# A change to a kernel

A Trainium2 kernel in Tile for eight cores. Each change is traced through the code before it is run; then its result is given, and at the end why.

## The inputs

From the reference program:

~~~python
D_MODEL = 2048
BATCH = 1
SEQ = 512
DEPTH = 1
HEAD_DIM = 128
N_HEADS_A = 8
N_HEADS_B = 8
D_A = N_HEADS_A * HEAD_DIM
D_B = N_HEADS_B * HEAD_DIM
D_MIX = D_A + D_B
Q_RANK = 512
IDX_HEADS = 16
IDX_DIM = 64
TOPK_MAX = 256
N_BUCKETS = 32
MAX_DISTANCE = 128
Q_BLOCK = 128
N_GROUPS = 4
EXPERTS_PER_GROUP = 8
N_EXPERTS = N_GROUPS * EXPERTS_PER_GROUP
EXPERT_TOPK = 2
D_EXPERT = 512
MOE_BLOCK = 128
N_MOD = 6
EPS = 1e-6
IN_COLS = (Q_RANK, HEAD_DIM, HEAD_DIM, IDX_DIM, IDX_HEADS, D_B, D_B, D_B)
D_IN = sum(IN_COLS)
kernel_name = "hymba_dsa_stickbreak_hmoe_layer"
_drawn_inputs = setup_float32
def setup_float32(seed: int = 0) -> dict:
    key = jax.random.key(0)
    ks = jax.random.split(key, 24)
    f = jnp.float32
    nrm = lambda k, shape, s: jax.random.normal(k, shape, f) * s
    L, D = DEPTH, D_MODEL
    return {
        "x": nrm(ks[0], (BATCH, SEQ, D), 1.0),
        "c": nrm(ks[1], (BATCH, D), 1.0),
        "w_mod": nrm(ks[2], (L, D, N_MOD * D), 0.5 * D ** -0.5),
        "b_mod": nrm(ks[3], (L, N_MOD * D), 0.02),
        "ln1_g": 1.0 + nrm(ks[4], (L, D), 0.02),
        "w_in": nrm(ks[5], (L, D, D_IN), D ** -0.5),
        "q_norm_g": 1.0 + nrm(ks[6], (L, Q_RANK), 0.02),
        "w_q_up": nrm(ks[7], (L, Q_RANK, D_A + IDX_HEADS * IDX_DIM), Q_RANK ** -0.5),
        "q_gain": 1.0 + nrm(ks[8], (L, HEAD_DIM), 0.02),
        "k_gain": 1.0 + nrm(ks[9], (L, HEAD_DIM), 0.02),
        "rel_bias": nrm(ks[10], (N_BUCKETS, N_HEADS_A), 0.5),
        "gn_a": 1.0 + nrm(ks[11], (L, D_A), 0.02),
        "gn_b": 1.0 + nrm(ks[12], (L, D_B), 0.02),
        "w_out": nrm(ks[13], (L, D_MIX, D), D_MIX ** -0.5),
        "ln2_g": 1.0 + nrm(ks[14], (L, D), 0.02),
        "router_g": nrm(ks[15], (L, D, N_GROUPS), D ** -0.5),
        "router_e": nrm(ks[16], (L, D, N_EXPERTS), D ** -0.5),
        "w_gate": nrm(ks[17], (L, N_EXPERTS, D, D_EXPERT), D ** -0.5),
        "w_up": nrm(ks[18], (L, N_EXPERTS, D, D_EXPERT), D ** -0.5),
        "w_down": nrm(ks[19], (L, N_EXPERTS, D_EXPERT, D), D_EXPERT ** -0.5),
    }
def setup_float32(seed=0):
    import zlib
    import numpy as np
    out = dict(_drawn_inputs(seed))
    spreads = {}
    factors = {'ln1_g': 4.006,
     'q_norm_g': 4.74,
     'q_gain': 8.0,
     'k_gain': 8.0,
     'gn_a': 8.0,
     'gn_b': 7.873,
     'ln2_g': 4.507}
    for name, (base, spread) in spreads.items():
        noise = np.random.default_rng([zlib.crc32(name.encode()), seed]).standard_normal(out[name].shape)
        drawn = base * np.exp(spread * noise) if base else spread * noise
        out[name] = __import__('jax').numpy.asarray(drawn.astype(out[name].dtype))
    for name, factor in factors.items():
        out[name] = (out[name] * factor).astype(out[name].dtype)
    return out
def setup_inputs():
    return {k: jnp.asarray(v).astype(jnp.bfloat16) for k, v in setup_float32(0).items()}
~~~

## The kernel

This version passes the check below. Parts that the changes do not touch are left out, as marked.

~~~python
import math
from contextlib import ExitStack
import numpy as np
import ml_dtypes
import concourse.bass as bass
from concourse import mybir
F32 = mybir.dt.float32
BF16 = mybir.dt.bfloat16
AF = mybir.ActivationFunctionType
ALU = mybir.AluOpType
AX = mybir.AxisListType
ALL = ("core_a", "core_b", "hbm")
GROUPS = [list(range(8))]
P = 128
NEG = -1.0e30
CAP = 64
# ... lines 17 to 31 left out
def _constants():
# ... lines 33 to 55 left out
    oh = np.zeros((33, 1024), f)
    for j in range(32):
        oh[j] = (bk == j) & (d >= 0)
    oh[32] = np.where(d < 0, NEG, 0.0)
    return f32, b16.astype(ml_dtypes.bfloat16), oh.astype(ml_dtypes.bfloat16)
def kernel(tc, ins, outs):
    nc = tc.nc
    out = outs[0]
    V, A, G, T = nc.vector, nc.scalar, nc.gpsimd, nc.tensor
    pid = nc.partition_id()
    cf, cb, coh = _constants()
    cf_d = nc.inline_tensor(cf, name="cst_f32")
    cb_d = nc.inline_tensor(cb, name="cst_b16")
    coh_d = nc.inline_tensor(coh, name="cst_oh")
    f2_d = nc.dram_tensor("bias_rows", [8, 576], BF16)
    ET = mybir.EngineType
    es = ExitStack()
    with es:
        big = es.enter_context(tc.sbuf_pool(name="big", bufs=6))
        exp_ = es.enter_context(tc.sbuf_pool(name="ex", bufs=2))
        cst = es.enter_context(tc.sbuf_pool(name="cst", bufs=1))
        psum = es.enter_context(tc.psum_pool(name="psum", bufs=8))
        es2 = ExitStack()
        wk = es2.enter_context(tc.sbuf_pool(name="wk", bufs=1))
        es3 = ExitStack()
        es3.enter_context(tc.manual_schedule(engines={ET.PE, ET.Activation, ET.DVE, ET.SP}))
        def bigt(name, shape, dt=BF16):
            return big.tile(shape, dt, name=name, tag="big")
        def ext(name, shape, dt=BF16):
            return exp_.tile(shape, dt, name=name, tag="ex")
        def ps(name="ps"):
            return psum.tile([P, 512], F32, name=name, tag="ps")
        def psb(name="psb"):
            return psum.tile([P, 1024], BF16, name=name, tag="ps")
        def w2(name):
            return wk.tile([P, 512], F32, name=name, tag="w2", bufs=4)
# ... lines 92 to 98 stand in the diff
            tc.add_manual_dep(dma.ins, gate.ins.name, mybir.DependencyInfo(mybir.DependencyClass.Sync, mybir.DependencyReason.DATA), reason="pace the loads")
        def weave(*gens):
            gens = list(gens)
            while gens:
                for g in list(gens):
# ... lines 104 to 157 stand in the diff
        V.memset(oneb[:], 1.0)
        gvec = cst.tile([P, 1], F32, name="gvec")
        V.memset(gvec[:], 1.0)
        def rstd_act(ssq, n, dst):
            A.activation(dst, ssq, AF.Ln, bias=epsb[:dst.shape[0], 0:1], scale=1.0 / n)
            return A.activation(dst, dst, AF.Exp, scale=-0.5)
# ... lines 164 to 173 left out
        def matvec(w, dst, bsl):
            pm = ps("pm")
            for v in range(2):
                for m in range(2):
                    for k in range(16):
                        i = (v * 2 + m) * 2
                        T.matmul(pm[:, i:i + 2], w[:, k, v, m::2], c2[:, k, :], start=(k == 0), stop=(k == 15))
            V.tensor_reduce(dst.rearrange("p v m -> p (v m)"), pm[:, 0:8].rearrange("p (i t) -> p i t", t=2), axis=AX.X, op=ALU.add)
            V.tensor_tensor(dst, dst, bsl, op=ALU.add)
        modo = cst.tile([P, 2, 2], F32, name="modo")
        matvec(wmA, modo[:], bmod[:, 0:2, :])
        modA = cst.tile([P, 8, 4], F32, name="modA")
# ... lines 186 to 191 stand in the diff
        sh = cst.tile([P, 16, 2], BF16, name="sh")
        shv = sh[:].rearrange("p (r m) l -> p r m l", m=2)
        V.tensor_copy(shv[:, :, :, 0], modA[:, :, 0:2])
        V.tensor_tensor(shv[:, :, :, 1], modA[:, :, 0:2], shv[:, :, :, 0], op=ALU.subtract)
        NS = 106
        wsh = wk.tile([P, 16, NS], BF16, name="wsh", tag="wsh")
        pbs = ps("pbs")
        for k in range(16):
            T.matmul(pbs[0:NS, 0:2], wraw[:, k, 0:NS], sh[:, k, :], start=(k == 0), stop=(k == 15))
        for k in range(16):
            A.activation(wsh[:, k, :], wraw[:, k, 0:NS], AF.Copy, scale=A1f[:, k:k + 1])
# ... lines 203 to 232 stand in the diff
        R1 = k2("R1", [P, 512], F32)
        V.tensor_copy(R1[:], pr[:])
        shr = k2("shr", [P, 512], F32)
        V.tensor_tensor(shr[0:NS, :], pps[0:NS, :], R1[0:NS, :], op=ALU.mult)
        V.tensor_scalar(shr[0:NS, :], shr[0:NS, :], bsh[0:NS, 0:1], None, op0=ALU.add)
# ... lines 238 to 240 left out
        gate_e1 = V.scalar_tensor_tensor(shs[0:NS, 1, :], shr[0:NS, :], gvec[0:NS, 0:1], shs[0:NS, 0, :], op0=ALU.mult, op1=ALU.subtract)
# ... lines 242 to 253 left out
        with tc.collective(replica_groups=GROUPS, shared_outs=[cq[:], ki[:], wi[:], ka[:], va[:], sc8[:]], sems=2) as cc:
            s0, s1 = cc.sems
            sh4 = shs[:].rearrange("p l (s t) -> p s l t", s=8)
            inc = 0
            for j in range(4):
                for l in range(2):
                    inc += cc.remote_dma_broadcast_einops(cq[:, j, l], sh4[16 * j:16 * j + 16, :, l], remote_sem=s0, rearrange="R p S t -> S (R p) t")
            for a in range(2):
                inc += cc.remote_dma_broadcast_einops(ki[a * 64:a * 64 + 64], shs[96:104], remote_sem=s0, repeat="R p l f -> S (R p) l f")
            inc += cc.remote_dma_broadcast_einops(wi[:], shr[104:106, :].rearrange("p (s t) -> p s t", s=8), remote_sem=s0, rearrange="R p S t -> S (R p) t")
            inc1 = cc.remote_dma_broadcast_einops(ka[:], shr[64:80, :], remote_sem=s1, repeat="R p f -> S (R p) f")
            inc1 += cc.remote_dma_broadcast_einops(va[:], shs[80:96], remote_sem=s1, repeat="R p l f -> S (R p) l f")
# ... lines 266 to 274 stand in the diff
            for v in range(2):
# ... lines 276 to 320 stand in the diff
        bqk = cst.tile([P, 3], F32, name="bqk")
        ppj = [None] * 3
# ... lines 323 to 334 stand in the diff
            nl = 2 if j < 2 else 1
            for k in ks:
                for l in range(nl):
# ... lines 338 to 348 stand in the diff
                c0 = half * 1024 + (q4 * 4 + c4) * P
                for l in range(2):
                    for j in range(4):
                        T.matmul(pq[:, c4 * 64:(c4 + 1) * 64], wq[:, j, c0:c0 + P], cq[:, j, l, :], start=(j == 0 and l == 0), stop=(j == 3 and l == 1))
            return pq
        qix = wk.tile([P, 2, 8, 64], BF16, name="qix")
        for q4 in range(2):
            pq = qup(1, q4)
            A.copy(qix[:, 0, q4 * 4:q4 * 4 + 4, :].rearrange("p c t -> p (c t)"), pq[:, 0:256])
            sub(pq[:, 0:256], qix[:, 0, q4 * 4:q4 * 4 + 4, :].rearrange("p c t -> p (c t)"), qix[:, 1, q4 * 4:q4 * 4 + 4, :].rearrange("p c t -> p (c t)"))
        pw = ps("pw")
        wi2 = wk.tile([16, 2, 64], F32, name="wi2")
        for a in range(2):
            V.tensor_copy(wi2[:, a, :], wi[:])
        T.matmul(pw[:, 0:16], wi2[:].rearrange("p a t -> p (a t)"), I32[0:16, 0:16], start=True, stop=True)
# ... lines 364 to 370 stand in the diff
        V.tensor_scalar(cmask[:], pcm[:, 0:256], -1.0e29, NEG, op0=ALU.is_lt, op1=ALU.mult)
        acc = cmask
        for cp in range(4):
            for par in range(2):
                px = ps("px")
                pr_ = slice(par * 64, par * 64 + 64)
# ... lines 377 to 381 left out
                                     start=(n_ == 0), stop=(n_ == 2))
                rl = w2("rl")
                A.activation(rl[:], px[:], AF.Relu)
                for h2 in range(2):
                    hd = (2 * cp + h2) * 2 + par
# ... lines 387 to 392 stand in the diff
        thr = cst.tile([P, 1], F32, name="thr")
        gates = {}
        def topk_gen():
            for r in range(16):
                cur = acc if r == 0 else work
                V.max(top[:, r * 8:(r + 1) * 8], cur[:])
                if r < 15:
                    V.match_replace(work[:], top[:, r * 8:(r + 1) * 8], cur[:], -3.0e38)
                yield
            psw = ps("psw")
            T.matmul(psw[:, 0:128], SWAP, top[:], start=True, stop=True)
            mrg = wk.tile([P, 130], F32, name="mrg")
            V.tensor_tensor(mrg[:, 0:127], top[:, 0:127], psw[:, 126::-1], op=ALU.min)
            V.tensor_copy(mrg[:, 127:128], top[:, 127:128])
            V.tensor_copy(mrg[:, 128:129], psw[:, 127:128])
            V.tensor_reduce(thr[:], mrg[:, 0:129], axis=AX.X, op=ALU.max)
            gates["nm"] = V.tensor_scalar(nmh[:], acc[:], thr[:, 0:1], NEG, op0=ALU.is_lt, op1=ALU.mult)
# ... lines 410 to 416 left out
        modB = cst.tile([P, 4, 2], F32, name="modB")
        A2 = cst.tile([P, 2], F32, name="A2")
        s2 = cst.tile([P, 2, 2], BF16, name="s2")
        e3 = cst.tile([P, 38], F32, name="e3")
        xTo = k2("xTo", [P, 2, 512])
        def prep_gen():
            pe8 = ps("pe8")
            T.matmul(pe8[:, 0:64], ONES[0:8, :], sc8[:], start=True, stop=True)
# ... lines 425 to 437 stand in the diff
            yield
            for q4 in range(2):
# ... lines 440 to 446 stand in the diff
                rd = w2("rdq")
                V.scalar_tensor_tensor(rd[:, 0:256].rearrange("p (h t) -> p h t", h=4), pn[:, 0:256].rearrange("p (h t) -> p h t", h=4), 1.0 / 128.0,
                                       epq[:].unsqueeze(1).to_broadcast([P, 4, 64]), op0=ALU.mult, op1=ALU.add)
                A.activation(rd[:, 0:256], rd[:, 0:256], AF.Ln)
                A.activation(rd[:, 0:256], rd[:, 0:256], AF.Exp, scale=-0.5)
                yield
                V.scalar_tensor_tensor(rd[:, 0:256], pq[:, 0:256], g2s[:, 0:1], rd[:, 0:256], op0=ALU.mult, op1=ALU.mult)
                qs_ = slice(q4 * 256, q4 * 256 + 256)
                A.copy(qan[:, 0, qs_], rd[:, 0:256])
                G.tensor_tensor(out=qan[:, 1, qs_], in0=rd[:, 0:256], in1=qan[:, 0, qs_], op=ALU.subtract)
                yield
            pva = psb("pva")
            for l in range(2):
                for i in range(4):
                    T.transpose(pva[:, (l * 4 + i) * P:(l * 4 + i + 1) * P], va[:, l, i * P:(i + 1) * P], I16)
            A.copy(vaT[:].rearrange("p l i d -> p (l i d)"), pva[:])
            yield
        hl = []
        def evac(j):
            t = w2(f"ev{j}")
            if j == 0:
                V.scalar_tensor_tensor(t[:], ppj[j][:], sc, R1[:], op0=ALU.mult, op1=ALU.mult)
            else:
                V.tensor_tensor(t[:], ppj[j][:], R1[:], op=ALU.mult)
            h_, l_ = b1(f"h{j}"), b1(f"l{j}")
            A.activation(h_[:], t[:], AF.Identity, bias=bqk[:, j:j + 1])
            V.scalar_tensor_tensor(l_[:], t[:], bqk[:, j:j + 1], h_[:], op0=ALU.add, op1=ALU.subtract)
            hl.append((h_, l_))
        vbT = k2("vbT", [P, 2, 4, P])
        obs = k2("obs", [P, 2, 512])
# ... lines 477 to 542 stand in the diff
                    T.matmul(pob[:, i * P:512], vbT[:, l, i, :], al[i][:], start=(i == 0 and l == 0), stop=(i == 3 and l == 1))
            V.tensor_copy(gb32[:], gnb[:])
            A.activation(obs[:, 0, :], pob[:], AF.Copy, scale=gb32[:, 0:1])
            sqb = b1("sqb")
            A.activation(sqb[:], pob[:], AF.Square)
            gates["obs"] = V.scalar_tensor_tensor(obs[:, 1, :], pob[:], gb32[:, 0:1], obs[:, 0, :], op0=ALU.mult, op1=ALU.subtract)
# ... lines 549 to 553 left out
        rab = k2("rab", [P, 8, 64], F32)
        rao = wk.tile([P, 64], F32, name="rao")
        sb8 = k2("sb8", [8, 512], F32)
        def soft_gen():
            psa = ps("psa")
            st_ = {}
            def s1(j):
# ... lines 561 to 577 left out
            def s3(j):
                pe, sm = st_[j]
                V.reciprocal(sm[:], sm[:])
                dg = wk.tile([P, P], BF16, name="dg", tag="dg", bufs=2)
                V.tensor_scalar(dg[:], I16, sm[:, 0:1], None, op0=ALU.mult)
                ptt = ps("ptt")
# ... lines 584 to 590 stand in the diff
                poa = ps("poa")
                for i in range(4):
                    for l in range(2):
                        T.matmul(poa[:, 0:P], vaT[:, l, i, :], pT[:, i * P:(i + 1) * P], start=(i == 0 and l == 0), stop=(i == 3 and l == 1))
                og_ = wk.tile([P, 2, 64], F32, name="og_", tag="og_", bufs=2)
                V.tensor_tensor(og_[:], poa[:, 0:P].rearrange("p (h t) -> p h t", h=2), gna[:, 2 * j:2 * j + 2].unsqueeze(2).to_broadcast([P, 2, 64]), op=ALU.mult)
# ... lines 597 to 628 left out
            yield
            s4(3)
            s5(2)
            s5(3)
            yield
            gates["rao"] = rstd_act(psa[:, 0:64], 1024.0, rao[:])
# ... lines 635 to 648 stand in the diff
        V.tensor_copy(e3[:, 0:2], modB[:, 1, :])
        prb = ps("prb")
        for m in range(2):
            for l in range(2):
                T.matmul(prb[:, 0:36], s2[:, m, l:l + 1].to_broadcast([P, P]), rout[:, m, :], start=(m == 0 and l == 0), stop=(m == 1 and l == 1))
# ... lines 654 to 672 stand in the diff
            for m in range(2):
                for h4 in range(4):
                    for l in range(2):
                        o0 = l * 256 + h4 * 64
                        T.matmul(pA[m][:], wo[:, g * 4 + h4, m::2], oag[:, g, :, o0:o0 + 64],
# ... lines 678 to 689 left out
        pB = [ps(f"pB{m}") for m in range(2)]
        for m in range(2):
            for h in range(8):
                for l in range(2):
                    T.matmul(pB[m][:], wo[:, 8 + h, m::2], obg[:, h, l * 512:l * 512 + 512], start=(h == 0 and l == 0), stop=(h == 7 and l == 1))
# ... lines 695 to 701 stand in the diff
            V.scalar_tensor_tensor(t[:], pB[m][:], modB[:, 0, m:m + 1], RB[:], op0=ALU.mult, op1=ALU.mult)
            V.tensor_tensor(x1[:, m, :], x1[:, m, :], t[:], op=ALU.add)
            A.activation(x1h[:, m, :], x1[:, m, :], AF.Copy, scale=A2[:, m:m + 1])
            V.scalar_tensor_tensor(x1l[:, m, :], x1[:, m, :], A2[:, m:m + 1], x1h[:, m, :], op0=ALU.mult, op1=ALU.subtract)
            A.activation(sq2[:, m, :], x1[:, m, :], AF.Square)
            ptr = psb("ptr")
# ... lines 708 to 721 left out
        with tc.collective(replica_groups=GROUPS, shared_outs=[partg[:], h2a[:]], sems=3) as cc:
            i0 = cc.remote_dma_broadcast_einops(partg[:], part[:], remote_sem=cc.sems[0], repeat="R p f -> S p R f")
            im = [cc.remote_dma_broadcast_einops(h2a[:, m], h2r[:, m].rearrange("p b c -> p (b c)"), remote_sem=cc.sems[1 + m], repeat="R p f -> S p R f") for m in range(2)]
            cc.wait_inc(cc.sems[0], i0, acquire=[partg[:]])
            for m in range(2):
                cc.wait_inc(cc.sems[1 + m], im[m], acquire=[h2a[:, m]])
        lgs = cst.tile([P, 148], F32, name="lgs")
        V.tensor_reduce(lgs[:], partg[:].rearrange("p r c -> p c r"), axis=AX.X, op=ALU.add)
        es3.close()
        es2.close()
# ... lines 732 to 738 stand in the diff
            load_expert(bigt, i)
        r2 = cst.tile([P, 4], F32, name="r2")
        rstd_act(lgs[:, 144:148], 2048.0, r2[:])
        lg = wk2.tile([P, 4, 36], F32, name="lg")
        V.tensor_tensor(lg[:], lgs[:, 0:144].rearrange("p (b c) -> p b c", b=4), r2[:].unsqueeze(2).to_broadcast([P, 4, 36]), op=ALU.mult)
        V.tensor_tensor(lg[:], lg[:], rbias[:].unsqueeze(1).to_broadcast([P, 4, 36]), op=ALU.add)
# ... lines 745 to 769 left out
        V.tensor_tensor(den, se, sg, op=ALU.mult)
# ... lines 771 to 795 left out
        rsl = wk2.tile([P, 256], F32, name="rsl")
        A.copy(rsl[:], prs[:, 0:256])
        XT = wk2.tile([P, 16, 256], BF16, name="XT")
        for m in range(2):
            for r in range(8):
                k = r * 2 + m
# ... lines 802 to 808 stand in the diff
        V.tensor_copy(gah[:, :, 0, :], ga[:])
        sub(ga[:], gah[:, :, 0, :], gah[:, :, 1, :])
        ST = wk2.tile([P, 2, 512], BF16, name="ST")
        gsl = wk2.tile([P, 2], F32, name="gsl")
        for pr_ in range(2):
            cs_ = slice(pr_ * 128, pr_ * 128 + 128)
# ... lines 815 to 845 left out
                py = ps("py")
# ... lines 847 to 855 left out
        Y = ext("Y", [P, 2, 8, 512])
# ... lines 857 to 863 left out
        with tc.collective(replica_groups=GROUPS, shared_outs=[Yr[:]], sems=2) as cc:
            inc = [cc.remote_dma_broadcast_einops(Yr[:, m], Y[:, m], remote_sem=cc.sems[m], rearrange="R p S f -> S p R f") for m in range(2)]
            for m in range(2):
                cc.wait_inc(cc.sems[m], inc[m], acquire=[Yr[:, m]])
# ... lines 868 to 881 left out
        with tc.collective(replica_groups=GROUPS, shared_outs=[fin[:]], sems=2) as cc:
            inc = [cc.remote_dma_broadcast_einops(fin[:, g], orf[:, g], remote_sem=cc.sems[g], repeat="R p f -> S p R f") for g in range(2)]
            for g in range(2):
                cc.wait_inc(cc.sems[g], inc[g], acquire=[fin[:, g]])
# ... lines 886 to 888 left out
def x_in_rows(ins, i):
    return ins["x"][0][i * P:(i + 1) * P, :]
~~~

## The check

Each version is built for the chip and then run in the instruction-level simulator with its race detector on. The run must end, and the outputs must be finite and agree with the reference within bounds. A version can fail by a data race, a semaphore race, a deadlock, NaN or inf, wrong values, a read of memory that it has not written, or a refusal by the build. The simulator fills memory that was never written with NaN and refuses most reads of bytes that still belong to an earlier tile. Tile gives a tile its slot at its first write; tiles of one tag take their slots in the order in which the code first writes them, while other ready work may be reordered; a deadlock over slots is found when the kernel is built. The race detector takes semaphore waits and drains, with what follows from them, as order. Queue order serves between TensorE's matmuls and transposes, except in the row-tile case below; on another engine it does not order a compute instruction's write after an earlier compute instruction's read, whatever the distance. It also counts as data races, when nothing orders them, two engines on one PSUM bank and 32-partition quadrant, reads included; two matmuls from different row tiles of one tiling mode into one bank and quadrant; and two Pool instructions in which different Q7 cores both read or both write the same 16 partitions, the cores being counted from each operand's start partition. A wait on an engine's compute instruction covers its earlier compute instructions. Most reads of SBUF or PSUM bytes last written under another tensor's name are refused, padding included.

## Change 1, to the kernel above

~~~diff
--- before.py
+++ after.py
@@ -92,7 +92,7 @@
         def b1(name):
             return wk.tile([P, 512], BF16, name=name, tag="b1", bufs=7)
         def k2(name, shape, dt=BF16):
-            return wk.tile(shape, dt, name=name, tag="k2", bufs=10)
+            return wk.tile(shape, dt, name=name, tag="k2", bufs=9)
         def sub(hi_of, hi, lo):
             return V.tensor_tensor(lo, hi_of, hi, op=ALU.subtract)
         def after(dma, gate):
@@ -104,54 +104,50 @@
                     if next(g, "end") == "end":
                         gens.remove(g)
         A.preload_act_table_set(LNEXP)
-        c_sb = cst.tile([P, 16], BF16, name="c_sb")
-        nc.sync.dma_start(out=c_sb[:], in_=ins["c"][0].rearrange("(p k) -> p k", k=16))
+        def small(name, ap, shape):
+            t = cst.tile(shape, BF16, name=name)
+            nc.sync.dma_start(out=t[:], in_=ap)
+            return t
+        c_sb = small("c_sb", ins["c"][0].rearrange("(p k) -> p k", k=16), [P, 16])
+        xr = bigt("xr", [P, 4, 2048])
+        nc.sync.dma_start(out=xr[:, 0, :], in_=x_in_rows(ins, 0))
         wm = ins["w_mod"][0].rearrange("(p k) c -> p k c", k=16)
         wmA = bigt("wmA", [P, 16, 2, 256])
         for v in range(2):
             nc.sync.dma_start(out=wmA[:, :, v, :], in_=wm[:, :, bass.ds(pid * 256 + v * 2048, 256)])
         own = bass.ds(pid * 256, 256)
+        cbs = small("cbs", cb_d[:, :], [P, 9 * P + CAP])
+        bmod = cst.tile([P, 6, 2], BF16, name="bmod")
+        ln1 = cst.tile([P, 8, 2], BF16, name="ln1")
+        with nc.allow_non_contiguous_dma(reason="small vectors"):
+            nc.sync.dma_start(out=bmod[:], in_=ins["b_mod"][0].rearrange("(v q) -> v q", v=6)[:, own].rearrange("v (p m) -> p v m", m=2))
+            nc.sync.dma_start(out=ln1[:], in_=ins["ln1_g"][0].rearrange("(r p m) -> p r m", r=8, m=2))
+        rel = cst.tile([33, 8], BF16, name="rel")
+        V.memset(rel[:], 1.0)
+        nc.sync.dma_start(out=rel[0:32, :], in_=ins["rel_bias"][:, :])
+        oh = wk.tile([33, 1024], BF16, name="oh", tag="k2", bufs=9)
+        nc.sync.dma_start(out=oh[:], in_=coh_d[:, :])
         wraw = bigt("wraw", [P, 16, 490])
         w_in = ins["w_in"][0].rearrange("(r p m) c -> m p r c", r=8, m=2)
         wrv = wraw[:].rearrange("p (r m) c -> m p r c", m=2)
         for dst, n, base in ((0, 64, 0), (64, 16, 512), (80, 16, 640), (96, 8, 768), (104, 2, 832)):
             for m in range(2):
                 nc.sync.dma_start(out=wrv[m][:, :, dst:dst + n], in_=w_in[m][:, :, bass.ds(pid * n + base, n)])
-        def small(name, ap, shape):
-            t = cst.tile(shape, BF16, name=name)
-            nc.sync.dma_start(out=t[:], in_=ap)
-            return t
-        cbs = cst.tile([P, 9 * P + CAP], BF16, name="cbs")
-        nc.scalar.dma_start(out=cbs[:], in_=cb_d[:, :])
+        for i in range(1, 4):
+            nc.sync.dma_start(out=xr[:, i, :], in_=x_in_rows(ins, i))
         cfs = cst.tile([P, 3 * P], F32, name="cfs")
-        nc.scalar.dma_start(out=cfs[:], in_=cf_d[:, :])
-        bmod = cst.tile([P, 6, 2], BF16, name="bmod")
-        ln1 = cst.tile([P, 8, 2], BF16, name="ln1")
-        with nc.allow_non_contiguous_dma(reason="small vectors"):
-            nc.scalar.dma_start(out=bmod[:], in_=ins["b_mod"][0].rearrange("(v q) -> v q", v=6)[:, own].rearrange("v (p m) -> p v m", m=2))
-            nc.scalar.dma_start(out=ln1[:], in_=ins["ln1_g"][0].rearrange("(r p m) -> p r m", r=8, m=2))
+        nc.sync.dma_start(out=cfs[:], in_=cf_d[:, :])
         I32, SWAP, ONES = (cfs[:, j * P:(j + 1) * P] for j in range(3))
         cm = {n: cbs[:, j * P:(j + 1) * P] for j, n in enumerate(B16)}
         I16, ONES16 = cm["ident"], cm["ones"]
         IOTA = cbs[:, 9 * P:9 * P + CAP]
-        xr = bigt("xr", [P, 4, 2048])
-        for i in range(4):
-            nc.sync.dma_start(out=xr[:, i, :], in_=x_in_rows(ins, i))
         with nc.allow_non_contiguous_dma(reason="small vectors"):
             gq = small("gq", ins["q_norm_g"][0][bass.ds(pid * 64, 64)].rearrange("(p o) -> p o", o=1), [64, 1])
-            rel = cst.tile([33, 8], BF16, name="rel")
-            V.memset(rel[:], 1.0)
-            nc.sync.dma_start(out=rel[0:32, :], in_=ins["rel_bias"][:, :])
-            oh = wk.tile([33, 1024], BF16, name="oh", tag="w2", bufs=4)
-            nc.sync.dma_start(out=oh[:], in_=coh_d[:, :])
-            qgn = small("qgn", ins["q_gain"][0].rearrange("(p o) -> p o", o=1), [P, 1])
-            kgn = small("kgn", ins["k_gain"][0].rearrange("(p o) -> p o", o=1), [P, 1])
+        for m in range(2):
+            nc.sync.dma_start(out=wrv[m][:, :, 106:234], in_=w_in[m][:, :, bass.ds(pid * P + 848, P)])
         wq = bigt("wq", [P, 4, 2048])
         for r in range(8):
             nc.sync.dma_start(out=wq[r * 16:(r + 1) * 16], in_=ins["w_q_up"][0][r * 64:(r + 1) * 64, :].rearrange("(j p) c -> p j c", p=16))
-        for j in range(2):
-            for m in range(2):
-                nc.sync.dma_start(out=wrv[m][:, :, 106 + j * P:106 + (j + 1) * P], in_=w_in[m][:, :, bass.ds(pid * P + (848 + j * 1024), P)])
         epsb = cst.tile([P, 1], F32, name="epsb")
         V.memset(epsb[:], EPS)
         oneb = cst.tile([P, 1], F32, name="oneb")
@@ -186,6 +182,31 @@
         with tc.collective(replica_groups=GROUPS, shared_outs=[modA[:]], sems=1) as cc:
             inc = cc.remote_dma_broadcast_einops(modA[:], modo[:].rearrange("p v m -> p (v m)"), remote_sem=cc.sems[0], repeat="R p f -> S p R f")
             cc.wait_inc(cc.sems[0], inc, acquire=[modA[:]])
+        xT = bigt("xT", [P, 16, 512])
+        ssq = cst.tile([P, 4], F32, name="ssq")
+        rs1 = cst.tile([P, 4], F32, name="rs1")
+        def x_tr(i):
+            for hf in range(2):
+                pt = psb("pxt")
+                for k8 in range(8):
+                    k = hf * 8 + k8
+                    r, m = k // 2, k % 2
+                    T.transpose(pt[:, k8 * P:(k8 + 1) * P], xr[:, i, r * 256 + m:(r + 1) * 256:2], I16)
+                (V.tensor_copy if hf else A.copy)(xT[:, hf * 8:hf * 8 + 8, i * P:(i + 1) * P], pt[:].rearrange("p (k t) -> p k t", k=8))
+        def x_sq(i):
+            junk = wk.tile([P, 2048], BF16, name="junk", tag="m4", bufs=1)
+            if i % 2:
+                A.activation(junk[:], xr[:, i, :], AF.Square, accum_out=ssq[:, i:i + 1])
+            else:
+                V.scalar_tensor_tensor(junk[:], xr[:, i, :], 1.0, xr[:, i, :], op0=ALU.mult, op1=ALU.mult, accum_out=ssq[:, i:i + 1])
+        x_tr(0)
+        x_sq(0)
+        F = wk.tile([8, 1024], BF16, name="F", tag="k2", bufs=9)
+        for j in range(2):
+            pf = ps("pf")
+            T.matmul(pf[0:8, :], rel[:], oh[:, j * 512:(j + 1) * 512], start=True, stop=True)
+            A.copy(F[:, j * 512:(j + 1) * 512], pf[0:8, :])
+        nc.gpsimd.dma_start(out=f2_d[:, :], in_=F[:, bass.ds(448 - pid * 64, 576)])
         A1 = cst.tile([P, 8, 2], F32, name="A1")
         V.scalar_tensor_tensor(A1[:], modA[:, :, 2:4], 1.0, ln1[:], op0=ALU.add, op1=ALU.mult)
         A1f = A1[:].rearrange("p r m -> p (r m)")
@@ -203,30 +224,26 @@
             V.scalar_tensor_tensor(wraw[:, k, 0:NS], wraw[:, k, 0:NS], A1f[:, k:k + 1], wsh[:, k, :], op0=ALU.mult, op1=ALU.subtract)
         bsh = cst.tile([P, 1], F32, name="bsh")
         V.tensor_reduce(bsh[0:NS, :], pbs[0:NS, 0:2], axis=AX.X, op=ALU.add)
-        xT = bigt("xT", [P, 16, 512])
-        ssq = cst.tile([P, 4], F32, name="ssq")
-        rs1 = cst.tile([P, 4], F32, name="rs1")
         pps = ps("pps")
-        for i in range(4):
-            for hf in range(2):
-                pt = psb("pxt")
-                for k8 in range(8):
-                    k = hf * 8 + k8
-                    r, m = k // 2, k % 2
-                    T.transpose(pt[:, k8 * P:(k8 + 1) * P], xr[:, i, r * 256 + m:(r + 1) * 256:2], I16)
-                (V.tensor_copy if hf else A.copy)(xT[:, hf * 8:hf * 8 + 8, i * P:(i + 1) * P], pt[:].rearrange("p (k t) -> p k t", k=8))
-            if i % 2:
-                ts = slice((i - 1) * P, (i + 1) * P)
-                for k in range(16):
-                    T.matmul(pps[0:NS, ts], wsh[:, k, :], xT[:, k, ts], start=(k == 0), stop=False)
-                    T.matmul(pps[0:NS, ts], wraw[:, k, 0:NS], xT[:, k, ts], start=False, stop=(k == 15))
-        for i in range(4):
-            junk = wk.tile([P, 2048], BF16, name="junk", tag="m4", bufs=1)
-            if i % 2:
-                A.activation(junk[:], xr[:, i, :], AF.Square, accum_out=ssq[:, i:i + 1])
-            else:
-                V.scalar_tensor_tensor(junk[:], xr[:, i, :], 1.0, xr[:, i, :], op0=ALU.mult, op1=ALU.mult, accum_out=ssq[:, i:i + 1])
+        def sh_mm(h, ks):
+            ts = slice(h * 256, h * 256 + 256)
+            for k in ks:
+                T.matmul(pps[0:NS, ts], wsh[:, k, :], xT[:, k, ts], start=(k == 0), stop=False)
+                T.matmul(pps[0:NS, ts], wraw[:, k, 0:NS], xT[:, k, ts], start=False, stop=(k == 15))
+        x_tr(1)
+        x_sq(1)
+        sh_mm(0, range(8))
+        x_tr(2)
+        x_sq(2)
+        sh_mm(0, range(8, 16))
+        x_tr(3)
+        x_sq(3)
         rstd_act(ssq[:], 2048.0, rs1[:])
+        sh_mm(1, range(16))
+        biasT = wk.tile([P, 4, 512], BF16, name="biasT", tag="m4", bufs=1)
+        for h in range(8):
+            src = bass.AP(f2_d[:, :].tensor, h * 576, [[1, 64], [1, 512]])
+            nc.gpsimd.dma_start(out=biasT[(h % 2) * 64:(h % 2) * 64 + 64, h // 2, :], in_=src)
         pr = ps("pr")
         for i in range(4):
             T.matmul(pr[:, i * P:(i + 1) * P], rs1[:, i:i + 1].to_broadcast([P, P]), I32, start=True, stop=True)
@@ -266,9 +283,20 @@
             inc1 += cc.remote_dma_broadcast_einops(sc8[:], sqr1[:].rearrange("p (s t) -> p s t", s=8), remote_sem=s1, rearrange="R p S t -> S (R p) t")
             cc.wait_inc(s0, inc, acquire=[cq[:], ki[:], wi[:]])
             cc.wait_inc(s1, inc1, acquire=[ka[:], va[:], sc8[:]])
-        for m in range(2):
-            d = nc.sync.dma_start(out=wrv[m][:, :, 362:490], in_=w_in[m][:, :, bass.ds(pid * P + 2896, P)])
-            after(d, gate_e1)
+        for j in (1, 2):
+            for m in range(2):
+                d = nc.sync.dma_start(out=wrv[m][:, :, 106 + j * P:106 + (j + 1) * P], in_=w_in[m][:, :, bass.ds(pid * P + (848 + j * 1024), P)])
+                if j == 2:
+                    after(d, gate_e1)
+        with nc.allow_non_contiguous_dma(reason="small vectors"):
+            qgn = small("qgn", ins["q_gain"][0].rearrange("(p o) -> p o", o=1), [P, 1])
+            kgn = small("kgn", ins["k_gain"][0].rearrange("(p o) -> p o", o=1), [P, 1])
+            ln2 = small("ln2", ins["ln2_g"][0][own].rearrange("(p m) -> p m", m=2), [P, 2])
+            gna = small("gna", ins["gn_a"][0].rearrange("(h p) -> p h", p=P), [P, 8])
+            gnb = small("gnb", ins["gn_b"][0][bass.ds(pid * P, P)].rearrange("(p o) -> p o", o=1), [P, 1])
+            rout = cst.tile([P, 2, 36], BF16, name="rout")
+            nc.sync.dma_start(out=rout[:, :, 0:4], in_=ins["router_g"][0][own, :].rearrange("(p m) c -> p m c", m=2))
+            nc.sync.dma_start(out=rout[:, :, 4:36], in_=ins["router_e"][0][own, :].rearrange("(p m) c -> p m c", m=2))
         wmB = []
         for j in range(2):
             wmB.append(bigt(f"wmB{j}", [P, 16, 2, 256]))
@@ -276,45 +304,27 @@
                 nc.sync.dma_start(out=wmB[j][:, :, v, :], in_=wm[:, :, bass.ds(pid * 256 + (2 * j + v + 2) * 2048, 256)])
         wo = wk.tile([P, 16, 256], BF16, name="wo")
         nc.sync.dma_start(out=wo[:], in_=ins["w_out"][0].rearrange("(k p) c -> p k c", p=P)[:, :, own])
-        with nc.allow_non_contiguous_dma(reason="small vectors"):
-            ln2 = small("ln2", ins["ln2_g"][0][own].rearrange("(p m) -> p m", m=2), [P, 2])
-            gna = small("gna", ins["gn_a"][0].rearrange("(h p) -> p h", p=P), [P, 8])
-            gnb = small("gnb", ins["gn_b"][0][bass.ds(pid * P, P)].rearrange("(p o) -> p o", o=1), [P, 1])
-            rout = cst.tile([P, 2, 36], BF16, name="rout")
-            nc.sync.dma_start(out=rout[:, :, 0:4], in_=ins["router_g"][0][own, :].rearrange("(p m) c -> p m c", m=2))
-            nc.sync.dma_start(out=rout[:, :, 4:36], in_=ins["router_e"][0][own, :].rearrange("(p m) c -> p m c", m=2))
         ew = {}
         order = [(0, 0), (1, 0), (0, 1), (1, 1), (0, 2), (1, 2), (2, 0), (3, 0), (2, 1), (3, 1), (2, 2), (3, 2)]
-        def load_expert(pool_tile, i, gates=()):
+        pieces = []
+        def load_expert(pool_tile, i):
             e, which = order[i]
             name = ("w_gate", "w_up", "w_down")[which]
-            ds_ = []
-            if which < 2:
-                t = pool_tile(f"ew{e}{which}", [P, 16, 512])
-                src = ins[name][0, e].rearrange("(r p m) c -> p r (m c)", r=8, m=2)
-                tv = t[:].rearrange("p (r m) c -> p r (m c)", m=2)
-                for hf in range(2):
-                    ds_.append(nc.sync.dma_start(out=tv[:, hf * 4:hf * 4 + 4], in_=src[:, hf * 4:hf * 4 + 4]))
-            else:
-                t = pool_tile(f"ew{e}{which}", [P, 4, 2048])
-                src = ins[name][0, e].rearrange("(p k) c -> p k c", k=4)
-                for hf in range(2):
-                    cs_ = slice(hf * 1024, hf * 1024 + 1024)
-                    ds_.append(nc.sync.dma_start(out=t[:, :, cs_], in_=src[:, :, cs_]))
+            shape = [P, 16, 512] if which < 2 else [P, 4, 2048]
+            t = pool_tile(f"ew{e}{which}", shape)
+            for q in range(4):
+                if which < 2:
+                    src = ins[name][0, e].rearrange("(r p m) c -> p r (m c)", r=8, m=2)[:, 2 * q:2 * q + 2]
+                    dst = t[:].rearrange("p (r m) c -> p r (m c)", m=2)[:, 2 * q:2 * q + 2]
+                else:
+                    cs_ = slice(q * 512, q * 512 + 512)
+                    src = ins[name][0, e].rearrange("(p k) c -> p k c", k=4)[:, :, cs_]
+                    dst = t[:, :, cs_]
+                d = nc.sync.dma_start(out=dst, in_=src)
+                if len(pieces) >= 3:
+                    after(d, pieces[-3])
+                pieces.append(d)
             ew[e, which] = t
-            for d, g in zip(ds_, gates):
-                if g is not None:
-                    after(d, g)
-        F = wk.tile([8, 1024], BF16, name="F", tag="m4", bufs=1)
-        for j in range(2):
-            pf = ps("pf")
-            T.matmul(pf[0:8, :], rel[:], oh[:, j * 512:(j + 1) * 512], start=True, stop=True)
-            V.tensor_copy(F[:, j * 512:(j + 1) * 512], pf[0:8, :])
-        nc.scalar.dma_start(out=f2_d[:, :], in_=F[:, bass.ds(448 - pid * 64, 576)])
-        biasT = wk.tile([P, 4, 512], BF16, name="biasT", tag="m4", bufs=1)
-        for h in range(8):
-            src = bass.AP(f2_d[:, :].tensor, h * 576, [[1, 64], [1, 512]])
-            nc.sync.dma_start(out=biasT[(h % 2) * 64:(h % 2) * 64 + 64, h // 2, :], in_=src)
         sc = 128.0 ** -0.5
         whi = bigt("whi", [P, 16, 384])
         pbq = ps("pbq")
@@ -323,12 +333,19 @@
         def qb_bias(j):
             for k in range(16):
                 T.matmul(pbq[:, 2 * j:2 * j + 2], wraw[:, k, 106 + j * P:106 + (j + 1) * P], sh[:, k, :], start=(k == 0), stop=(k == 15))
-        def qb_scale():
-            for j in range(2):
-                c_ = slice(106 + j * P, 106 + (j + 1) * P)
-                for k in range(16):
-                    A.activation(whi[:, k, j * P:(j + 1) * P], wraw[:, k, c_], AF.Copy, scale=A1f[:, k:k + 1])
-                    V.scalar_tensor_tensor(wraw[:, k, c_], wraw[:, k, c_], A1f[:, k:k + 1], whi[:, k, j * P:(j + 1) * P], op0=ALU.mult, op1=ALU.subtract)
+        def qb_scale(j, ks):
+            c_ = slice(106 + j * P, 106 + (j + 1) * P)
+            for k in ks:
+                A.activation(whi[:, k, j * P:(j + 1) * P], wraw[:, k, c_], AF.Copy, scale=A1f[:, k:k + 1])
+            if j == 0:
+                for k in ks:
+                    V.scalar_tensor_tensor(wraw[:, k, c_], wraw[:, k, c_], A1f[:, k:k + 1], whi[:, k, 0:P], op0=ALU.mult, op1=ALU.subtract)
+            else:
+                kk = slice(ks[0], ks[-1] + 1)
+                tmp = w2("wtmp")
+                tv = tmp[:].rearrange("p (k c) -> p k c", k=4)
+                G.tensor_tensor(out=tv, in0=wraw[:, kk, c_], in1=A1f[:, kk].unsqueeze(2).to_broadcast([P, 4, P]), op=ALU.mult)
+                G.tensor_tensor(out=wraw[:, kk, c_], in0=tv, in1=whi[:, kk, P:2 * P], op=ALU.subtract)
         def qb_mm(j, ks):
             if ppj[j] is None:
                 ppj[j] = ps(f"pp{j}")
@@ -338,11 +355,8 @@
                     w_ = whi[:, k, j * P:(j + 1) * P] if l == 0 else wraw[:, k, 106 + j * P:106 + (j + 1) * P]
                     T.matmul(ppj[j][:], w_, xT[:, k, :], start=(k == 0 and l == 0), stop=(k == 15 and l == nl - 1))
         qb_bias(0)
-        qb_bias(1)
-        qb_scale()
-        V.tensor_reduce(bqk[:, 0:2], pbq[:, 0:4].rearrange("p (j t) -> p j t", t=2), axis=AX.X, op=ALU.add)
-        V.tensor_scalar(bqk[:, 0:1], bqk[:, 0:1], sc, None, op0=ALU.mult)
-        qb_mm(0, range(0, 10))
+        qb_scale(0, range(16))
+        qb_mm(0, range(0, 9))
         def qup(half, q4):
             pq = ps("pq")
             for c4 in range(4):
@@ -364,7 +378,10 @@
         pcm = ps("pcm")
         for a in range(2):
             T.matmul(pcm[a * 64:a * 64 + 64, 0:256], cm["flip"][0:64, 0:64], biasT[0:64, 0, a * 256:a * 256 + 256], start=True, stop=True)
-        qb_mm(0, range(10, 16))
+        qb_mm(0, range(9, 16))
+        qb_bias(1)
+        V.tensor_reduce(bqk[:, 0:2], pbq[:, 0:4].rearrange("p (j t) -> p j t", t=2), axis=AX.X, op=ALU.add)
+        V.tensor_scalar(bqk[:, 0:1], bqk[:, 0:1], sc, None, op0=ALU.mult)
         wsc = wk.tile([P, 16], F32, name="wsc")
         V.tensor_copy(wsc[:], pw[:, 0:16])
         cmask = wk.tile([P, 256], F32, name="cmask")
@@ -387,6 +404,7 @@
                     nacc = wk.tile([P, 256], F32, name="acc", tag="acc", bufs=2)
                     V.scalar_tensor_tensor(nacc[:], rl[:, h2 * 256:h2 * 256 + 256], wsc[:, hd:hd + 1], acc[:], op0=ALU.mult, op1=ALU.add)
                     acc = nacc
+            qb_scale(1, range(4 * cp, 4 * cp + 4))
         work = wk.tile([P, 256], F32, name="work")
         top = wk.tile([P, 128], F32, name="top")
         nmh = wk.tile([P, 256], BF16, name="nmh")
@@ -425,13 +443,11 @@
             V.tensor_scalar(epq[:], pe8[:, 0:64], EPS / 512.0, EPS * EPS, op0=ALU.mult, op1=ALU.add)
             sqk = w2("sqk")
             A.activation(sqk[:], ka[:], AF.Square)
-            qb_mm(1, range(0, 4))
             pnk = ps("pnk")
             T.matmul(pnk[:], ONES, sqk[:], start=True, stop=True)
             rdk = w2("rdk")
             rstd_act(pnk[:], 128.0, rdk[:])
             yield
-            qb_mm(1, range(4, 8))
             G.tensor_tensor(out=rdk[:], in0=ka[:], in1=rdk[:], op=ALU.mult)
             A.copy(kan[:, 0, :], rdk[:])
             G.tensor_tensor(out=kan[:, 1, :], in0=rdk[:], in1=kan[:, 0, :], op=ALU.subtract)
@@ -440,7 +456,6 @@
                 pq = qup(0, q4)
                 sq_ = w2("sqq")
                 A.activation(sq_[:, 0:256], pq[:, 0:256], AF.Square)
-                qb_mm(1, range(8 + 4 * q4, 12 + 4 * q4))
                 pn = ps("pnq")
                 T.matmul(pn[:, 0:256], ONES, sq_[:, 0:256], start=True, stop=True)
                 yield
@@ -477,66 +492,93 @@
         sqbr = k2("sqbr", [1, 512], F32)
         gb32 = cst.tile([P, 1], F32, name="gb32")
         spx = wk.tile([P, 2, 1280], BF16, name="spx", tag="wsh")
-        def vproj_gen():
+        def mod_b(j):
+            matvec(wmB[j], modB[:, 2 * j:2 * j + 2, :], bmod[:, 2 + 2 * j:4 + 2 * j, :])
+        def pe_gen():
+            for q in range(4):
+                qb_mm(1, range(4 * q, 4 * q + 4))
+                yield
+                if q == 0:
+                    evac(0)
             qb_bias(2)
-            V.tensor_reduce(bqk[:, 2:3], pbq[:, 4:6].rearrange("p (j t) -> p j t", t=2), axis=AX.X, op=ALU.add)
-            V.tensor_tensor(whi[:, :, 256:384], wraw[:, :, 362:490], A1f.unsqueeze(2).to_broadcast([P, 16, P]), op=ALU.mult)
-            yield
+            for k in range(16):
+                A.activation(whi[:, k, 256:384], wraw[:, k, 362:490], AF.Copy, scale=A1f[:, k:k + 1])
+                if k % 4 == 3:
+                    yield
             for q in range(4):
                 qb_mm(2, range(4 * q, 4 * q + 4))
                 yield
-            evac(2)
-            V.tensor_copy(xTo[:], xT[:, bass.ds(pid * 2, 2), :])
-            yield
-            pv = psb("pv")
-            for l, v_ in enumerate(hl[2]):
-                for i in range(4):
-                    T.transpose(pv[:, (l * 4 + i) * P:(l * 4 + i + 1) * P], v_[:, i * P:(i + 1) * P], I16)
-            A.copy(vbT[:].rearrange("p l i d -> p (l i d)"), pv[:])
-            yield
-        def stick_gen(vp):
-            evac(0)
-            yield
             evac(1)
-            yield
-            (qh, ql), (kh, kl) = hl[0], hl[1]
+            mod_b(0)
+            yield
+            mod_b(1)
+            yield
+        def stick_gen():
             sph, spl, al, zz = {}, {}, {}, {}
             off = {3: 0, 2: 128, 1: 384, 0: 768}
+            (qh, ql), (kh, kl) = hl[0], hl[1]
+            sps = {}
             def zmm(i):
                 z = zz[i] = ps(f"z{i}")
                 ks = slice(i * P, (i + 1) * P)
                 for n_, (l, r) in enumerate(((kh, qh), (kh, ql), (kl, qh))):
                     T.matmul(z[:, i * P:512], l[:, ks], r[:, i * P:512], start=(n_ == 0), stop=(n_ == 2))
-            zmm(3)
-            for i in (3, 2, 1, 0):
+            def sp1(i):
                 n = 512 - 128 * i
-                if i:
-                    zmm(i - 1)
-                z = zz[i]
-                zr = z[:, i * P:512]
-                az, sp = w2("az"), w2("sp")
-                A.activation(az[:, 0:n], zr, AF.Abs)
-                A.activation(az[:, 0:n], az[:, 0:n], AF.Exp, scale=-1.0)
+                az = sps[i] = w2("az")
+                V.tensor_scalar(az[:, 0:n], zz[i][:, i * P:512], 40.0, None, op0=ALU.min)
+                A.activation(az[:, 0:n], az[:, 0:n], AF.Exp)
                 A.activation(az[:, 0:n], az[:, 0:n], AF.Ln, bias=oneb[:, 0:1])
-                next(vp, None)
-                yield
-                V.scalar_tensor_tensor(sp[:, 0:n], zr, 0.0, az[:, 0:n], op0=ALU.max, op1=ALU.add)
+            def sp2(i):
+                n = 512 - 128 * i
+                sp = sps[i]
+                V.tensor_tensor(sp[:, 0:n], zz[i][:, i * P:512], sp[:, 0:n], op=ALU.max)
                 V.tensor_tensor(sp[:, 0:P], sp[:, 0:P], cm["strict"], op=ALU.mult)
                 sph[i], spl[i] = (spx[:, l, off[i]:off[i] + n] for l in range(2))
-                A.copy(sph[i], sp[:, 0:n])
+                V.tensor_copy(sph[i], sp[:, 0:n])
                 sub(sp[:, 0:n], sph[i], spl[i])
-                next(vp, None)
-                yield
+            def fin_(i):
+                n = 512 - 128 * i
+                z = zz[i]
                 T.matmul(z[:, i * P:(i + 1) * P], I16, cm["nmask"], start=False, stop=False, skip_group_check=True)
                 for j in range(3, i - 1, -1):
                     for q_, s_ in enumerate((sph[j], spl[j])):
                         T.matmul(z[:, j * P:512], cm["ntri"] if j == i else cm["nones"], s_, start=False,
                                  stop=(j == i and q_ == 1), skip_group_check=True)
                 al[i] = wk.tile([P, n], BF16, name=f"al{i}")
-                A.activation(al[i][:], zr, AF.Exp)
-                yield
-            for _ in vp:
-                pass
+                A.activation(al[i][:], z[:, i * P:512], AF.Exp)
+            zmm(0)
+            sp1(0)
+            zmm(1)
+            yield
+            sp1(1)
+            zmm(2)
+            yield
+            sp2(0)
+            sp1(2)
+            zmm(3)
+            yield
+            evac(2)
+            yield
+            sp2(1)
+            sp1(3)
+            yield
+            V.tensor_copy(xTo[:], xT[:, bass.ds(pid * 2, 2), :])
+            pv = psb("pv")
+            for l, v_ in enumerate(hl[2]):
+                for i in range(4):
+                    T.transpose(pv[:, (l * 4 + i) * P:(l * 4 + i + 1) * P], v_[:, i * P:(i + 1) * P], I16)
+            A.copy(vbT[:].rearrange("p l i d -> p (l i d)"), pv[:])
+            yield
+            sp2(2)
+            yield
+            sp2(3)
+            fin_(3)
+            fin_(2)
+            yield
+            fin_(1)
+            fin_(0)
+            yield
             pob = ps("pob")
             for i in range(4):
                 for l in range(2):
@@ -584,7 +626,7 @@
                 for i in range(4):
                     T.matmul(ptt[:, i * P:(i + 1) * P], pe[:, i * P:(i + 1) * P], dg[:], start=True, stop=True)
                 pT = b1("pT")
-                A.copy(pT[:], ptt[:])
+                (V.tensor_copy if j % 2 else A.copy)(pT[:], ptt[:])
                 st_[j] = [pT]
             def s4(j):
                 pT = st_[j][0]
@@ -635,14 +677,13 @@
         def seq(*gens):
             for g in gens:
                 yield from g
-        prep, topk = prep_gen(), topk_gen()
-        weave(topk, prep)
+        weave(topk_gen(), prep_gen(), pe_gen())
+        load_expert(bigt, 0)
+        load_expert(bigt, 1)
+        load_expert(bigt, 2)
         soft = soft_gen()
-        for _ in range(2):
-            next(soft)
-        weave(soft, stick_gen(vproj_gen()))
-        for j in range(2):
-            matvec(wmB[j], modB[:, 2 * j:2 * j + 2, :], bmod[:, 2 + 2 * j:4 + 2 * j, :])
+        next(soft)
+        weave(soft, stick_gen())
         V.scalar_tensor_tensor(A2[:], modB[:, 2, :], 1.0, ln2[:], op0=ALU.add, op1=ALU.mult)
         V.tensor_copy(s2[:, :, 0], modB[:, 1, :])
         sub(modB[:, 1, :], s2[:, :, 0], s2[:, :, 1])
@@ -654,19 +695,19 @@
         V.tensor_copy(e3[:, 2:38], prb[:, 0:36])
         e3g = cst.tile([P, 8, 38], F32, name="e3g")
         oag = ext("oag", [P, 2, 8, 512])
-        with tc.collective(replica_groups=GROUPS, shared_outs=[oag[:], rab[:], e3g[:]], sems=2) as cc:
+        with tc.collective(replica_groups=GROUPS, shared_outs=[oag[:], rab[:]], sems=2) as cc:
             s0, s1 = cc.sems
             incs = [cc.remote_dma_broadcast_einops(oag[:, g], oas[:, g].rearrange("p l h t -> p (l h t)"), remote_sem=cc.sems[g], repeat="R p f -> S p R f") for g in range(2)]
             incs[1] += cc.remote_dma_broadcast_einops(rab[:], rao[:], remote_sem=s1, repeat="R p f -> S p R f")
-            incs[1] += cc.remote_dma_broadcast_einops(e3g[:], e3[:], remote_sem=s1, repeat="R p f -> S p R f")
             cc.wait_inc(s0, incs[0], acquire=[oag[:, 0]])
-            cc.wait_inc(s1, incs[1], acquire=[oag[:, 1], rab[:], e3g[:]])
+            cc.wait_inc(s1, incs[1], acquire=[oag[:, 1], rab[:]])
         obg = ext("obg", [P, 8, 1024])
-        with tc.collective(replica_groups=GROUPS, shared_outs=[obg[:], sb8[:]], sems=1) as cc:
+        with tc.collective(replica_groups=GROUPS, shared_outs=[obg[:], sb8[:], e3g[:]], sems=1) as cc:
             inc = cc.remote_dma_broadcast_einops(obg[:], obs[:].rearrange("p l f -> p (l f)"), remote_sem=cc.sems[0], repeat="R p f -> S p R f")
             inc += cc.remote_dma_broadcast_einops(sb8[:], sqbr[:], remote_sem=cc.sems[0], repeat="R p f -> S (R p) f")
-            cc.wait_inc(cc.sems[0], inc, acquire=[obg[:], sb8[:]])
-        for i in range(5):
+            inc += cc.remote_dma_broadcast_einops(e3g[:], e3[:], remote_sem=cc.sems[0], repeat="R p f -> S p R f")
+            cc.wait_inc(cc.sems[0], inc, acquire=[obg[:], sb8[:], e3g[:]])
+        for i in range(3, 6):
             load_expert(bigt, i)
         pA = [ps(f"pA{m}") for m in range(2)]
         for g in range(2):
@@ -695,7 +736,7 @@
         x1h = k2("x1h", [P, 2, 512])
         x1l = k2("x1l", [P, 2, 512])
         sq2 = k2("sq2", [P, 2, 512])
-        h2r = k2("h2r", [P, 2, 4, P])
+        h2r = cst.tile([P, 2, 4, P], BF16, name="h2r")
         prt = ps("prt")
         for m in range(2):
             t = w2("ta")
@@ -732,7 +773,6 @@
         wk2 = es.enter_context(tc.sbuf_pool(name="wk2", bufs=1, reuse_waits="tile"))
         def big2(name, shape):
             return wk2.tile(shape, BF16, name=name, tag="big2", bufs=2)
-        load_expert(bigt, 5)
         for i in (6, 7):
             load_expert(big2, i)
         for i in range(8, 12):
@@ -802,7 +842,7 @@
                 pxt = ps("pxt2")
                 for b in range(4):
                     T.matmul(pxt[:, 0:256], h2a[:, m, r, b * P:(b + 1) * P], selv[:, b, :], start=(b == 0), stop=(b == 3))
-                t = wk2.tile([P, 256], F32, name="xtt", tag="xtt", bufs=3)
+                t = wk2.tile([P, 256], F32, name="xtt", tag="xtt", bufs=2)
                 V.tensor_tensor(t[:], pxt[:, 0:256], rsl[:], op=ALU.mult)
                 A.activation(XT[:, k, :], t[:], AF.Identity, bias=e3g[:, r, m:m + 1])
         gah = wk2.tile([P, 4, 2, 4], BF16, name="gah")
~~~

### Trace

1. Inventory, in the diff's order.
 - `k2` goes from 10 to 9 slots.
 - Loads are reordered. `xr` now precedes `wmA`. `cbs`, `cfs`, `bmod` and `ln1` move to SP. `oh` moves from `w2` to `k2`. `wraw` columns 234:362 load later.
 - `x_tr`, `x_sq` and `sh_mm` replace the two x loops. `F` goes to tag `k2`. `f2_d` and `biasT` move to Pool DMAs.
 - The vectors `qgn` to `rout` load after the first gather. `load_expert` uses quarters chained by `after(d, pieces[-3])`.
 - `qb_scale(j, ks)` does the product and subtraction of j=1 on Pool through a `w2` tile.
 - `pe_gen` takes `qb_mm(1)`, `qb_mm(2)` and the modulation products. `stick_gen` has a new softplus and four live `z` banks.
 - `pT` is copied by V on odd j. Experts 0..2 load before the attention and 3..5 after it.
 - `e3g` moves to the `obg` collective, `h2r` to `cst`, and `xtt` from 3 to 2 slots.

2. Names and early writers. `small` and `own` precede their first use. `rel` is memset on V, then rows 0:32 come by DMA, so all 33 rows are written before `T.matmul(pf[0:8, :], rel[:], oh[...])`. `oh` has 33 rows and is loaded whole. `qgn` and `kgn` are now defined after the first gather. The visible reader of what they probably scale is `g2s` in `prep_gen`, but the lines computing it are left out. Nothing printed reads them earlier.

3. `F` and `f2_d`. `A.copy` fills both halves of `F`. The slice starts at 448 - 64·pid: for pid 0 it is 448:1024, for pid 7 it is 0:576. Both are inside 1024. The readers start at `h * 576` and reach 63 + 511 = 574, inside the row. Does anything order the Pool DMA read of `f2_d` after the Pool DMA write? The same queue would not, per the Trainium skill's page on DMA. The dependence is on one tensor, though, and Tile tracks accesses and emits a semaphore. `biasT` gets both 64-partition halves and all four `h // 2` planes.

4. Tag `m4`, one slot: junk0 (V), junk1 (A), junk2 (V), junk3 (A), then `biasT`. Each junk tile ends in the instruction that writes it. junk1 waits on V's `x_sq(0)`, which needs only `xr` row 0. No wait points forward.

5. `pps`. `sh_mm(0, range(8))` starts at k=0 for columns 0:256 and finishes with `range(8, 16)`. Only then does `sh_mm(1, ...)` start columns 256:512. That start clears bits of the bank, not data, and group 0 is already complete. `x_tr(0)` and `x_tr(1)` precede half 0; `x_tr(3)` precedes half 1. The transposes between go to other banks.

6. Big slots, six. The order is xr, wmA, wraw, wq, xT, wmB0 (all six), wmB1, whi. wmA ends at the first `matvec` and xr at `x_sq(3)`, both before whi in code order, so wmB1 and whi have slots. Experts 0..2: after the weave, wq is done (`qup(0, 1)`), wraw is done (the `A.activation` loop in `pe_gen`), whi is done (`qb_mm(2)`), and wmB0 and wmB1 are done (`mod_b`). That is five free. xT stays for `V.tensor_copy(xTo[:], ...)`. Experts 3..5 take the other two plus xT. Up to `es3.close()`, SP never waits for a release later than its own place.

7. `pieces[-3]` is always an earlier DMA. The first three carry no dependence, and the fourth depends on piece 0. No cycle arises, also after `es3.close()`: experts 8..11 wait for the releases of earlier experts.

8. q/k/v-b projections. `qb_bias(1)` reads raw columns 234:362 before `qb_scale(1, ...)` alters them in the cp loop. Its start clears bits over columns 0:2 of `pbq`, whose group is complete. The reduce of `pbq[:, 0:4]` follows both. `qb_bias(2)` reads raw 362:490, and its reduce line is still there as context.
 For j=1 with cp=0, kk is 0:4; with cp=3 it is 12:16. `tv` is [P,4,128], 512 fp32, exactly the `w2` tile. Pool touches only SBUF, all operands start at partition 0, so cores keep their own 16 partitions. The two Pool operations and the PE read of `wraw` are tracked dependencies.

9. `evac` order. `evac(0)` comes in `pe_gen`'s second trip, after `qb_mm(0)` has stopped and bqk 0 is scaled. `evac(1)` follows all four `qb_mm(1)` trips, and `evac(2)` is in `stick_gen`. The appends therefore come 0, 1, 2, and `stick_gen` unpacks `hl[0], hl[1]` after the weave has ended. `R1` lives until `evac(2)`.

10. Softplus. For z ≤ 40 it is ln(1 + e^z), which exceeds z, so the max keeps it. For z > 40 the clipped term is about 40 and the max returns z. e^40 is about 2.4e17, finite in fp32. For very negative z the result is about 0, as max(z, 0) plus a small logarithm was. The V max has one PSUM input. The strict mask multiplies finite numbers.

11. `fin_` order is 3, 2, 1, 0, and every `sph[j]` exists by then. For i=2, j=3 uses `z[:, 384:512]` with width 128, and j=2 uses 256:512 with width 256. Bits are set by `zmm`, and no other group starts in those banks, so start=False adds.

12. Slots during soft and stick. Do four `z` tiles overfill eight banks? At `zmm(3)`: z0..z3 and pp2 make 5, beside soft's own tiles. `evac(2)` then drops pp2. At `pv`: psa, 4 z and pv make 6. pbq was released in `pe_gen`. That leaves two for soft: `ptt` ends at the pT copy inside `s3`, and `poa` has its printed reader in `s4`. The s1 and s2 lines and the yield pattern are left out, so only a printed overfill could count, and there is none.
 `w2`, four slots: az0 and az1; sp2(0) frees az0 before az2. At `evac(2)` there are az1, az2 and ev2, three. `b1`: four of h/l until `zmm(3)`, then h2 and l2. That is lighter than holding all six.

13. `pe_gen` woven with prep and topk: pbq, pp0, pp1, pe8 and pnk make 5 at its start, and pm comes after `evac(1)`. Fewer than eight.

14. `k2` with nine slots. `oh` and `F` end before the attention, and late `h2r` has left the tag. Printed residents around the attention are R1 (until `evac(2)`), kan, qan, vaT (tags not shown), xTo, vbT, obs and sqbr, then rab and sb8. Later come x1h, x1l and sq2, after sqbr and obs are sent. The printed count stays within nine; unseen `k2` tiles cannot be counted.

15. `e3g` in the `obg` collective: the increment joins one semaphore, `inc` sums three sends, and the wait uses that sum. The acquire list names `e3g[:]`. `e3` is complete before either collective. The printed reader, `bias=e3g[:, r, m:m + 1]`, comes long after.

16. Space. `wk` loses 2 KiB and `cst` gains 2 KiB for `h2r`. In the `wk2` phase `xtt` gives back 1 KiB, net +1 KiB. The total cannot be formed from the printed lines.

17. Weighing. The riskiest new access is the four simultaneous `z` banks beside soft's tiles. Step 12 closes it as far as printed: six long-lived banks, with `evac(2)` freeing one before `pv`. The second risk is the tighter `k2`, where a slot deadlock or a small space excess could hide in left-out lines. Ordering, accumulation bits, values and collective counts all close on printed lines. The forecast is that it passes, with slot deadlock as the main alternative.

Verdict before the run: it passes the check (chance of passing: 75 in 100).

### Result

The version read memory that it had not written, or went out of bounds.

~~~text
concourse.bass_interp.WorkerFailure: Worker process crashed during simulation: 1 (exit code 1), 2 (exit code 1), 3 (exit code 1), 4 (exit code 1), 5 (exit code 1), 6 (exit code 1), 7 (exit code 1), 8 (exit code 1)
Worker 1 raised RuntimeError: Attempt to read data for sbuf tensor bqk_559 (id: 60) accessed memory that's uninitialized
(The other workers' errors are in this exception's `raised`, and on stderr.)
~~~

## Trying a fix

Worker 1 reports a read of bytes of `bqk` that nothing has written; the message does not name the column. `bqk` has three columns. The reduce of `pbq[:, 0:4]` writes columns 0 and 1. `evac(2)` reads `bqk[:, 2:3]` twice, as the bias of `h2` and as the scalar of `l2`. The change deleted the reduce of `pbq[:, 4:6]` together with `vproj_gen`. `pe_gen` keeps `qb_bias(2)`, which fills those PSUM columns, but nothing moves them into `bqk`. Step 8 counts that reduce as still present, which is wrong. A repair must write column 2 before `evac(2)`. Directly behind `qb_bias(2)` is where the kernel had it, while `pbq` is live; a memset would drop the bias. `evac(0)` and `evac(1)` have their columns.

~~~diff
--- before.py
+++ after.py
@@ -502,4 +502,5 @@
                     evac(0)
             qb_bias(2)
+            V.tensor_reduce(bqk[:, 2:3], pbq[:, 4:6].rearrange("p (j t) -> p j t", t=2), axis=AX.X, op=ALU.add)
             for k in range(16):
                 A.activation(whi[:, k, 256:384], wraw[:, k, 362:490], AF.Copy, scale=A1f[:, k:k + 1])
~~~

The restored reduce sums the two halves of the shift product into column 2, and the weave that holds it ends before `stick_gen` reaches `evac(2)`. It needs no tile and no space, and holds `pbq` only until one V instruction after its last matmul. The build already accepted the slots. What remains is a race or a wrong value in the later attention or expert part, which the early stop could have hidden. Chance of passing: 82 in 100.

The patched version passed the check.

The run confirms the cause: with column 2 of `bqk` written, the whole check passes, races and values included; the patched version was not run on a chip. The patch cures the fault, since the shift term of v is summed again. It gives up no part of the change and adds only the V instruction that was lost. By the order of write and read alone, a later place in `pe_gen` would do as well, but it would hold `pbq` longer.

## Why change 1 failed

The check's own rule decides: bytes must be written before they are read. A tile whose columns are filled by separate instructions is not covered by the write of its neighbours. Before the change, `vproj_gen` reduced `pbq[:, 4:6]` directly after `qb_bias(2)` and reached its `evac(2)` only later.

A chip would be harmed (not run). By the code, `evac(2)` would add whatever bytes stood in that column to v, instead of the shift term.

The trace in hindsight. Step 8 went wrong. It says of `qb_bias(2)` that "its reduce line is still there as context". The diff prints `-            V.tensor_reduce(bqk[:, 2:3], pbq[:, 4:6]...` with a minus sign. Only `qb_bias(2)` above it is context, and the next lines of `pe_gen` are the `A.activation(whi[:, k, 256:384], ...)` loop.

Step 9 then checked the order of the three `evac` calls, the scaling of column 0 and the lifetime of `R1`, but not who writes the bias column that `evac(2)` reads. Step 17's claim that the values close on printed lines falls with step 8. Listing the writers of the three columns would have shown it: 0:2 by one reduce, 0:1 again by the scaling, 2:3 by none.

Step 1 listed what `pe_gen` takes over and never what the removed `vproj_gen` had done. In the patched version the last read of `pbq` comes directly after `qb_bias(2)`, still inside `pe_gen`, so step 12's statement that `pbq` was released there stands.

To carry over. When a change dissolves one generator into others, match every removed line that writes columns still read afterwards to a line of the new version that writes them before that read. Do it column by column for a tile such as `bqk`, whose parts are filled by separate instructions.
